# A change to a kernel

A Trainium2 kernel in raw Bass. Each change is traced through the code before it is run; then its result is given, and at the end why.

## The inputs

From the reference program:

~~~python
D_MODEL = 1024
BATCH = 1
SEQ = 1024
DEPTH = 2
DEC_BATCH = 8
DEC_SEQ = 1
PAST_LEN = 4096
PAGE_SIZE = 128
N_META = 16
N_A_LAYERS = DEPTH // 2
N_B_LAYERS = DEPTH - N_A_LAYERS
POOL_WINDOWS = (2, 4, 8, 16)
N_POOL_GROUPS = len(POOL_WINDOWS)
POOL_GROUP = D_MODEL // N_POOL_GROUPS
POOL_HIST = max(POOL_WINDOWS) - 1
N_HEADS = 8
QK_NOPE = 128
QK_ROPE = 64
V_HEAD = 128
Q_LORA = 384
KV_LORA = 256
ROPE_THETA = 10000.0
D_FF = -(-8 * D_MODEL // (3 * 256)) * 256
ALPHA = (2 * DEPTH) ** 0.25
BETA = (8 * DEPTH) ** -0.25
Q_BLOCK = 128
LN_EPS = 1e-5
RMS_EPS = 1e-6
SM_SCALE = (QK_NOPE + QK_ROPE) ** -0.5
kernel_name = "yoco_pool_mla_decoder_step"
_drawn_inputs = setup_inputs
def setup_inputs(seed: int = 0) -> dict:
    key = jax.random.key(seed)
    ks = jax.random.split(key, 24)
    n_pages = PAST_LEN // PAGE_SIZE
    n_used = DEC_BATCH * n_pages
    n_pool_pages = n_used + n_used // 4
    def nrm(k, shape, scale):
        return jax.random.normal(k, shape, jnp.float32) * scale
    page_table = jax.random.permutation(ks[5], n_pool_pages)[:n_used].reshape(DEC_BATCH, n_pages).astype(jnp.int32)
    return {
        'x_prompt': nrm(ks[0], (BATCH, SEQ, D_MODEL), 1.0),
        'x_sample': nrm(ks[1], (DEC_BATCH, DEC_SEQ, D_MODEL), 1.0),
        'state_pool': nrm(ks[2], (N_A_LAYERS, DEC_BATCH, POOL_HIST, D_MODEL), 1.0),
        'cache_ckv': nrm(ks[3], (n_pool_pages, PAGE_SIZE, KV_LORA), 1.0),
        'cache_kpe': nrm(ks[4], (n_pool_pages, PAGE_SIZE, QK_ROPE), 1.0),
        'page_table': page_table,
        'meta_tokens': nrm(ks[6], (N_META, D_MODEL), 1.0),
        'ln_g': 1.0 + nrm(ks[7], (DEPTH, 2, D_MODEL), 0.01),
        'ln_b': nrm(ks[8], (DEPTH, 2, D_MODEL), 0.01),
        'pool_w': nrm(ks[9], (N_A_LAYERS, N_POOL_GROUPS, POOL_GROUP, POOL_GROUP), POOL_GROUP ** -0.5 * BETA),
        'pool_scale': 1.0 + nrm(ks[10], (N_A_LAYERS, D_MODEL), 0.1),
        'w_gate': nrm(ks[11], (DEPTH, D_MODEL, D_FF), D_MODEL ** -0.5),
        'w_up': nrm(ks[12], (DEPTH, D_MODEL, D_FF), D_MODEL ** -0.5),
        'w_down': nrm(ks[13], (DEPTH, D_FF, D_MODEL), D_FF ** -0.5 * BETA),
        'wq_a': nrm(ks[14], (N_B_LAYERS, D_MODEL, Q_LORA), D_MODEL ** -0.5),
        'q_norm': 1.0 + nrm(ks[15], (N_B_LAYERS, Q_LORA), 0.01),
        'wq_b': nrm(ks[16], (N_B_LAYERS, Q_LORA, N_HEADS * (QK_NOPE + QK_ROPE)), Q_LORA ** -0.5),
        'wo': nrm(ks[17], (N_B_LAYERS, N_HEADS * V_HEAD, D_MODEL), (N_HEADS * V_HEAD) ** -0.5 * BETA),
        'wkv_a': nrm(ks[18], (D_MODEL, KV_LORA + QK_ROPE), D_MODEL ** -0.5),
        'kv_norm': 1.0 + nrm(ks[19], (KV_LORA,), 0.01),
        'wkv_b': nrm(ks[20], (KV_LORA, N_HEADS, QK_NOPE + V_HEAD), KV_LORA ** -0.5),
    }
def setup_inputs(seed=0):
    import zlib
    import numpy as np
    out = dict(_drawn_inputs(seed))
    spreads = {}
    factors = {'cache_ckv': 5.899,
     'cache_kpe': 8.0,
     'ln_g': 2.744,
     'ln_b': 2.685,
     'q_norm': 8.0,
     'kv_norm': 5.781}
    for name, (base, spread) in spreads.items():
        noise = np.random.default_rng([zlib.crc32(name.encode()), seed]).standard_normal(out[name].shape)
        drawn = base * np.exp(spread * noise) if base else spread * noise
        out[name] = __import__('jax').numpy.asarray(drawn.astype(out[name].dtype))
    for name, factor in factors.items():
        out[name] = (out[name] * factor).astype(out[name].dtype)
    return out
~~~

## The kernel

This version passes the check below. Parts that the changes do not touch are left out, as marked.

~~~python
from contextlib import ExitStack
import numpy as np
import concourse.bass as bass
from concourse import mybir
from concourse.alu_op_type import AluOpType as ALU
F32 = mybir.dt.float32
F32R = mybir.dt.float32r
I32 = mybir.dt.int32
ACT = mybir.ActivationFunctionType
AX = mybir.AxisListType
P = 128
BANK = 512
# ... lines 13 to 19 left out
def rope_angles(pos, half):
    inv = (ROPE_THETA ** (-np.arange(half) / half)).astype(np.float32)
    ang = (np.asarray(pos, np.float32)[:, None] * inv[None, :]).astype(np.float32).astype(np.float64)
    return np.cos(ang).astype(np.float32), np.sin(ang).astype(np.float32)
# ... lines 24 to 36 left out
def kept_constants(n_heads, n_samples, past, half, scale):
# ... lines 38 to 55 left out
    cos, sin = rope_angles([past], half)
    two = np.stack([np.tile(cos[0], 4), np.tile(np.concatenate([-sin[0], sin[0]]), 2)], 1)
# ... lines 58 to 84 left out
def rope_rows(seq, ns, nm, past, half):
    tiles = seq // P
    out = np.zeros((P, tiles + 1, 4 * half), np.float32)
    cos, sin = rope_angles(nm + np.arange(seq), half)
    all4 = np.concatenate([cos, cos, -sin, sin], 1)
    out[:, :tiles] = all4.reshape(tiles, P, 4 * half).transpose(1, 0, 2)
    cos, sin = rope_angles([past] * ns + list(range(nm)), half)
    out[:ns + nm, tiles] = np.concatenate([cos, cos, -sin, sin], 1)
    return out.reshape(P, -1)
def rope_columns(seq, nm, half, scale):
    cos, sin = rope_angles(nm + np.arange(seq), half)
    c = np.tile((cos * np.float32(scale)).T, (4, 1))
# ... lines 97 to 99 left out
class Sems:
    STAGES = ("mix", "ffn0", "att", "ffn1")
    def __init__(self, ctx, nc, tiles, steps):
# ... lines 103 to 105 left out
        every.update({n: 2 * tiles + 1 for n in ("turned", "turned_hi", "turned_lo")})
# ... lines 107 to 113 left out
    def shared(self, name):
# ... lines 115 to 117 left out
        before = self.STAGES[:self.STAGES.index(stage)]
        return rest, sum(self.totals[b].get(rest, 0) for b in before)
# ... lines 120 to 127 left out
    def __init__(self, eng, sem, base=0):
        self.eng, self.sem, self.base, self.n = eng, sem, base, 0
# ... lines 130 to 135 left out
def hi_part(act, hi, src, scale=1.0):
    return act.activation(hi, src, ACT.Copy, scale=scale)
def lo_part(dve, lo, src, hi, scale=None):
    if scale is None:
        return dve.tensor_tensor(lo, src, hi.bitcast(F32), ALU.subtract)
    return dve.scalar_tensor_tensor(out=lo, in0=src, scalar=scale, in1=hi.bitcast(F32),
                                    op0=ALU.mult, op1=ALU.subtract)
def product(pe, out, still, moving, start, stop):
    pe.matmul(out, still[0], moving[0], start=start, stop=False)
    pe.matmul(out, still[0], moving[1], start=False, stop=False)
    return pe.matmul(out, still[1], moving[0], start=False, stop=stop)
def product_tail(pe, out, still, moving, start, stop):
    pe.matmul(out, still, moving[0], start=start, stop=False)
    return pe.matmul(out, still, moving[1], start=False, stop=stop)
# ... lines 150 to 171 left out
def dve_add_unit(dve, k, ph, u, t, e, nt, scaled, chain):
# ... lines 173 to 175 left out
    ps = k.ps[:, unit_bank(2 * t + e), :]
    def add(part):
        if scaled:
            return dve.scalar_tensor_tensor(out=row, in0=row, scalar=ALPHA, in1=part, op0=ALU.mult, op1=ALU.add)
# ... lines 180 to 202 left out
def newton_rsqrt(dve, r, root, var_eps, tmp, chain):
    chain.link(dve.reciprocal(r, root))
    chain.link(dve.tensor_scalar(tmp, var_eps, r, r, ALU.mult, ALU.mult))
    chain.link(dve.tensor_scalar(tmp, tmp, -0.5, 1.5, ALU.mult, ALU.add))
    chain.link(dve.tensor_scalar(r, r, tmp, None, ALU.mult))
def dve_row_scale(dve, k, ph, t, nt, chain):
# ... lines 209 to 213 left out
    dve.tensor_scalar(k.shift[0:n, col], k.mean_var[0:n, t, 0:1], k.scale[0:n, col], -1.0,
                      ALU.mult, ALU.mult).then_inc(k.s[ph + "_scale"], 1)
# ... lines 216 to 221 left out
def pool_gain_bias(pool, k, ph, t, nt):
# ... lines 223 to 227 left out
    pool.tensor_tensor(row, row, k.gain[0:n, :], ALU.mult).then_inc(k.s[ph + "_gained"], 1)
# ... lines 229 to 263 left out
        src = k.ps[:, turn_bank(k, t, 0), 0:k.kc * nt].rearrange("p (j n) -> p j n", j=k.kc)
# ... lines 265 to 270 left out
    for n, src, hi, _ in turned_parts(k, ph, t, nt):
# ... lines 272 to 274 left out
    for n, src, hi, lo in turned_parts(k, ph, t, nt):
        dve.wait_ge(*k.s.at(ph + "_turned_hi", n + 1))
        lo_part(dve, lo, src, hi).then_inc(k.s[ph + "_turned_lo"], 1)
def pe_norm_stage(pe, k, ph, nt, units, turn, between=None):
    for step in range(k.tiles + 4):
        if step <= k.tiles:
            units(step)
        if between is not None:
# ... lines 283 to 285 left out
def act_norm_stage(act, k, ph, nt, turn, extra=None):
    for step in range(k.tiles + 4):
        if extra is not None:
# ... lines 289 to 295 left out
def dve_norm_stage(dve, k, ph, nt, turn, scaled, unit0=0, extra=None):
    chain = Chain(dve, *k.s.at(ph + "_norm_steps", 0))
    for step in range(k.tiles + 5):
        if turn and 4 <= step:
            dve_turned_lo(dve, k, ph, step - 4, nt)
        if extra is not None:
# ... lines 302 to 335 left out
def mixer_fold_gain(eng, k):
    chain = Chain(eng, k.s["pool_fold_steps"])
    eng.wait_ge(k.s["pool_w_in"], 32)
    for h in range(2):
        ins = eng.tensor_tensor(k.pool_raw[:, h:k.kc:2, :], k.pool_raw[:, h:k.kc:2, :],
                                k.pool_gain[:, :].rearrange("p (g e) -> p g e", g=4), ALU.mult)
# ... lines 342 to 353 left out
def mixer_pe(pe, k):
# ... lines 355 to 381 left out
    def unit(t, e):
        u = 2 * t + e
        if u == 0:
            pe.wait_ge(s["pool_w_lo"], 2)
        pe.wait_ge(s["pooled_lo"], 2 * t + 1 + e)
        pe_unit_free(pe, k, "mix", u)
        for g in (2 * e, 2 * e + 1):
            cols = slice((g % 2) * 256, (g % 2 + 1) * 256)
            for h in range(2):
                kc = 2 * g + h
                w = (k.pool_hi[:, kc, :], k.pool_lo[:, kc, :])
                if t < k.tiles:
                    mm = product(pe, k.ps[:, unit_bank(u), cols],
                                 (k.pooled_hi[:, t % 2, kc, :], k.pooled_lo[:, t % 2, kc, :]), w, h == 0, h == 1)
                else:
                    mm = product_tail(pe, k.ps[0:LO + nt, unit_bank(u), cols], k.pooled_tail[:, kc, 0:LO + nt],
                                      w, h == 0, h == 1)
        mm.then_inc(s["mix_unit_done"], 1)
    pool_half(0, 0)
    pool_half(0, 1)
    def units(t):
        for e in range(2):
            if t < k.tiles:
                pool_half(t + 1, e)
            unit(t, e)
# ... lines 407 to 410 left out
        src = k.ps[:, POOLED_BANKS[half], :].rearrange("p (j n) -> p j n", j=4)
        return (src, k.pooled_hi[:, t % 2, 4 * half:4 * half + 4, :], k.pooled_lo[:, t % 2, 4 * half:4 * half + 4, :])
    src = k.ps[:, POOLED_BANKS[half], 0:4 * nt].rearrange("p (j n) -> p j n", j=4)
# ... lines 414 to 460 left out
class Ffn:
# ... lines 462 to 503 left out
    def sp(self, sp):
# ... lines 505 to 520 left out
        def body(st, par):
            if isinstance(st, int) and st == 0:
                plan = [("g", 0), ("g", 1), ("g", 2)]
            elif isinstance(st, int) and st == self.steps - 1:
# ... lines 525 to 559 left out
    def weights(self, eng, st, chunk_slot, act):
# ... lines 561 to 568 left out
        elif not last:
            self.split_gate_up(eng, st, 4, 2 * st + 2, 0, act)
    def gate_up(self, pe, st, slot, p):
        k, ps = self.k, self.k.ps
# ... lines 573 to 591 left out
        k, nt, ps = self.k, self.nt, self.k.ps
# ... lines 593 to 622 left out
    def act(self, act):
# ... lines 624 to 640 left out
        def body(st, par):
# ... lines 642 to 648 left out
            if isinstance(st, int) and st == 0:
                for t in range(k.tiles + 1):
                    row = rows_of(k, t, nt)
                    act.wait_ge(*k.s.at(self.x_ph + "_turned", 17))
                    act.activation(row, row, ACT.Copy, scale=ALPHA).then_inc(self.s("x_scaled"), 1)
# ... lines 654 to 657 left out
    def dve(self, dve):
        k, nt = self.k, self.nt
        def mul(st, slot, p):
# ... lines 661 to 666 left out
            dve.tensor_tensor(k.hidden[:, g % 2, 0:b - a], k.silu[:, g % 2, 0:b - a], k.ps[:, 2 * (g % 2) + 1, 0:b - a],
                              ALU.mult).then_inc(self.s("h_mul"), 1)
# ... lines 669 to 754 left out
def latent_unit(pe, k, u):
# ... lines 756 to 765 left out
    bank = unit_bank(u)
    for kc in range(k.kc):
        hi, lo = k.lat_w(4 * (u // half) + kc // 2)
        wt = (hi[:, kc % 2, :], lo[:, kc % 2, :])
        if t < k.tiles:
            rows = slice(t * P, (t + 1) * P)
            mm = product(pe, k.ps[:, bank, 0:w], (k.xt_hi[:, kc, rows], k.xt_lo[:, kc, rows]), wt,
                         kc == 0, kc == k.kc - 1)
        else:
            mm = product_tail(pe, k.ps[0:LO + nt, bank, 0:w], k.xt_tail[:, kc, 0:LO + nt], wt,
# ... lines 776 to 799 left out
    ps = k.ps[:, u % 4, 0:LAT_BLOCKS * n].rearrange("p (b n) -> p b n", b=LAT_BLOCKS)
# ... lines 801 to 835 left out
def latent_dve(dve, k):
# ... lines 837 to 841 left out
        ps = k.ps[:, unit_bank(u), 0:w]
# ... lines 843 to 850 left out
    def finish(u):
# ... lines 852 to 860 left out
        chain.link(dve.tensor_scalar(k.lat_var[0:n, col], k.lat_ss[0:n, col], 1.0 / rms, RMS_EPS, ALU.mult, ALU.add))
        newton_rsqrt(dve, k.lat_scale[0:n, col], k.lat_root[0:n, col], k.lat_var[0:n, col], k.lat_newton[0:n, col], chain)
        ins = dve.scalar_tensor_tensor(out=out[:, 0:rms], in0=x[:, 0:rms], scalar=k.lat_scale[0:n, col],
                                       in1=gain[0:n, 0:rms], op0=ALU.mult, op1=ALU.mult)
# ... lines 865 to 869 left out
        ins = dve.tensor_tensor(out[:, r:r + 2 * h], x[:, r:r + 2 * h], table[:, 0:2 * h], ALU.mult)
        dve.tensor_tensor(k.rope_tmp[0:n, 0:h], x[:, r + h:r + 2 * h], table[:, 2 * h:3 * h], ALU.mult)
        chain.link(dve.tensor_tensor(k.rope_tmp[0:n, h:2 * h], x[:, r:r + h], table[:, 3 * h:4 * h], ALU.mult))
        chain.link(dve.tensor_tensor(out[:, r:r + 2 * h], out[:, r:r + 2 * h], k.rope_tmp[0:n, 0:2 * h], ALU.add))
        dve.tensor_copy(out[:, r + 2 * h:r + 4 * h], out[:, r:r + 2 * h]).then_inc(s["lat_ready"], 1)
    def lo(u):
        dve.wait_ge(s["lat_hi"], u + 1)
        src, hi, lo, sample = latent_parts(k, u)
        if sample is not None:
# ... lines 879 to 887 left out
                latent_split(dve, k, 4, False)
        if 1 <= step <= latent_tasks(k):
            finish(step - 1)
        if step >= 4:
            lo(step - 4)
def latent_pool(pool, k):
    pool.wait_ge(*k.s.at("ffn0_unit_done", 18 * k.ffn[0].steps))
    end = k.nm + k.seq
    for part in range(2):
        pool.memset(k.lat[:, part, 0:LAT_BLOCKS, end:k.keys].bitcast(F32), 0.0).then_inc(k.s["lat_pads"], 1)
def values_slot(h):
    return h % 3
# ... lines 900 to 929 stand in the diff
def score_pieces(k, i):
    w = k.nm + P * (i + 1)
    n = -(-w // BANK)
    if w % n:
        w = k.keys
    return n, w // n
def fills_of(i):
    blocks = [(b, b) for b in range(i + 2)]
    if i % 2:
        blocks[-1] = (i + 1, EXTRA_SLOT)
    return [blocks[a:a + 4] for a in range(0, len(blocks), 4)]
def runs_of(fill):
    runs = []
    for place, (b, slot) in enumerate(fill):
        if runs and runs[-1][1] + runs[-1][2] == slot:
            runs[-1][2] += 1
        else:
            runs.append([place, slot, 1])
# ... lines 948 to 953 left out
def heads_sp(sp, k):
# ... lines 955 to 991 left out
    sp.wait_ge(s["sq_taken"], 6 * (k.heads // 2))
def split_own(eng, k, h, act):
    s = k.s
    for n, (raw, parts) in enumerate(((k.wn_raw(h), k.wn), (k.wk_raw(h), k.wk))):
        if act:
            if n == 0:
                eng.wait_ge(*s.at("lat_raw_in%d" % (h % 2), 32 + 32 * (h // 2 + 1)))
                if h:
                    last = max(v for u, v in k.unit_no.items() if u[0] in ("qn", "kn") and u[1] == h - 1)
# ... lines 1001 to 1005 left out
def split_rotary(eng, k, j, act):
    s = k.s
    if act:
        eng.wait_ge(s["lat_raw_in%d" % (2 + j % 2)], 32 + 32 * (j // 2 + 1))
        if j:
            eng.wait_ge(s["hd_unit_done"], k.unit_no["qp", j - 1, 1] + 1)
        hi_part(eng, k.wr[:, 0], k.wr_raw(j)).then_inc(s["wr_hi"], 1)
    else:
        eng.wait_ge(s["wr_hi"], j + 1)
        lo_part(eng, k.wr[:, 1], k.wr_raw(j), k.wr[:, 0]).then_inc(s["wr_lo"], 1)
def split_values(eng, k, j, act):
    s = k.s
    if act:
        eng.wait_ge(s["wv_in"], 32 * (j + 1))
        if j:
            eng.wait_ge(s["hd_unit_done"], k.unit_no["v", j - 1, 4] + 1)
        hi_part(eng, k.wv[:, 0], k.wv_raw).then_inc(s["wv_hi"], 1)
    else:
# ... lines 1024 to 1031 stand in the diff
            split_values(eng, k, h // 2 + 1, act)
def unit_out(k, kind, h, t, bank):
    if kind == "qn":
        cols = slice(t * BANK, (t + 1) * BANK)
        return k.ps[:, bank, :], k.qn[:, h % 2, 0, cols], k.qn[:, h % 2, 1, cols]
    w = k.keys // 3
    cols = slice(t * w, (t + 1) * w)
    return k.ps[:, bank, 0:w], k.kn[:, h % 2, 0, cols], k.kn[:, h % 2, 1, cols]
def values_parts(k, j, t, bank):
    out = k.ps[:, bank, :].rearrange("p (b h e) -> p b h e", b=2, h=2)
    for h in range(2):
        v = k.v[:, :, values_slot(2 * j + h)]
# ... lines 1044 to 1051 left out
def heads_pe(pe, k):
# ... lines 1053 to 1055 left out
    def unit(kind, h, t, bank):
        out = k.ps[:, bank, :]
        if kind in ("qp", "qn"):
            if kind == "qp":
                pe.wait_ge(s["wr_lo"], h + 1)
            else:
                pe.wait_ge(s["own_w_lo"], 2 * h + 1)
            cols = slice(k.nm + t * BANK, k.nm + (t + 1) * BANK)
            w = k.wr if kind == "qp" else k.wn
            for c in range(3):
                mm = product(pe, out, [w[:, p, c, :] for p in range(2)], (k.lat[:, 0, 3 + c, cols], k.lat[:, 1, 3 + c, cols]),
                             c == 0, c == 2)
        elif kind == "kn":
            pe.wait_ge(s["own_w_lo"], 2 * h + 2)
            w0 = k.keys // 3
            cols = slice(t * w0, (t + 1) * w0)
            for c in range(2):
                mm = product(pe, out[:, 0:w0], [k.wk[:, p, c, :] for p in range(2)],
                             (k.lat[:, 0, c, cols], k.lat[:, 1, c, cols]), c == 0, c == 1)
        else:
            pe.wait_ge(s["wv_lo"], h + 1)
            for b in range(2 * t, min(2 * t + 2, 9)):
                cols = slice(0, P) if b == 0 else slice(k.nm + (b - 1) * P, k.nm + b * P)
                for c in range(2):
                    mm = product(pe, out[:, 256 * (b % 2):256 * (b % 2) + 256],
                                 (k.lat[:, 0, c, cols], k.lat[:, 1, c, cols]), [k.wv[:, p, c, :] for p in range(2)],
                                 c == 0, c == 1)
# ... lines 1083 to 1123 stand in the diff
        for c in range(3):
            pe.matmul(out[:, 16:24], k.wr_raw(j)[:, c, :], k.lat_s[:, 3 + c, :], start=c == 0, stop=c == 2)
        for h in range(2):
            for c in range(2):
                mm = pe.transpose(k.ps[:, 2, (2 * h + c) * P:(2 * h + c + 1) * P], k.wk_raw(2 * j + h)[:, c, :], k.ident)
        mm.then_inc(s["sq_done"], 1)
    def sample_latent_queries(j):
        pe.wait_ge(s["sq_taken"], 6 * j + 1)
        pe.wait_ge(s["sq_copied"], 5 * j + 5)
        for h in range(2):
            for c in range(2):
                m = 2 * h + c
                mm = pe.matmul(k.ps[:, 2, 8 * m:8 * m + 8], k.key_w[:, m, :], k.sq_nope[:, h, :], start=True, stop=True)
        mm.then_inc(s["sq_done"], 1)
    def scores(h, i):
        m = 8 * h + i
        if m == 0:
            pe.wait_ge(s["hd_unit_lo"], len(PROLOGUE))
        if i == 0:
            pe.wait_ge(s["hd_unit_lo"], max(k.unit_no["qn", h, 0], k.unit_no["kn", h, 0]) + 1)
            pe.wait_ge(s["qp_lo"], 2 * h + 2)
# ... lines 1145 to 1166 stand in the diff
        q = slice(i * P, (i + 1) * P)
        qn, kn, qp = k.qn[:, h % 2], k.kn[:, h % 2], k.qp[:, h % 2, q]
        for p in range(pieces):
            out = k.ps[:, SCORE_BANKS[i % 2] + p, 0:w]
            cols = slice(p * w, (p + 1) * w)
            product(pe, out, (qn[:, 0, q], qn[:, 1, q]), (kn[:, 0, cols], kn[:, 1, cols]), True, False)
            pe.matmul(out, qp, k.lat[:, 0, 2, cols], start=False, stop=False)
            mm = pe.matmul(out, qp, k.lat[:, 1, 2, cols], start=False, stop=True)
        mm.then_inc(s["s_done"], 1)
    def turn(m, f):
        i = m % 8
        fills = fills_of(i)
        if f >= len(fills):
            return
        if f == 0:
            pe.wait_ge(s["p_ready"], m + 1)
            if m == 1:
                pe.wait_ge(s["hd_unit_lo"], len(PROLOGUE))
        g = FILLS_BEFORE[m] + f
        if g >= 2:
            pe.wait_ge(s["pt_lo"], RUNS_BEFORE[g - 1])
        for place, (b, slot) in enumerate(fills[f]):
            c0 = 0 if b == 0 else k.nm + (b - 1) * P
            mm = pe.transpose(k.ps[:, 5 + g % 2, place * P:(place + 1) * P], k.probs[:, m % 2, c0:c0 + P], k.ident)
        mm.then_inc(s["filled"], 1)
    def values(g):
        h, gp = g // 4, g % 4
        j, m = h // 2, 2 * g + 1
        fills = fills_of(m % 8)
        last_from = 4 * (len(fills) - 1)
        pe.wait_ge(s["pt_lo"], RUNS_BEFORE[FILLS_BEFORE[m + 1] - 1])
# ... lines 1198 to 1203 stand in the diff
        for n, (b, slot) in enumerate(slots):
            if n == last_from:
                pe.wait_ge(s["pt_lo"], RUNS_BEFORE[FILLS_BEFORE[m + 1]])
            mm = product(pe, out, (v[:, 0, b, :], v[:, 1, b, :]), (k.pt[:, 0, slot, :], k.pt[:, 1, slot, :]),
                         n == 0, n == len(slots) - 1)
        mm.then_inc(s["pv_done"], 1)
    for u in PROLOGUE:
        n = k.unit_no[u[:3]]
        if n >= 6:
            pe.wait_ge(s["hd_unit_lo"], n - 5)
        unit(*u)
    for m in range(8 * k.heads + 3):
# ... lines 1216 to 1241 stand in the diff
            if h:
                act.wait_ge(s["qp_steps"], 4 * (h - 1) + 2 * t + 2)
            for a in range(4):
                b = a ^ 1
                act.activation(k.swapped[t][32 * a:32 * a + 32, :], k.ps[32 * b:32 * b + 32, bank, :], ACT.Copy)\
                   .then_inc(s["swapped"], 1)
            return
        if kind == "v":
            for src, hi, _ in values_parts(k, h, t, bank):
                hi_part(act, hi, src).then_inc(s["v_hi"], 1)
            return
        src, hi, _ = unit_out(k, kind, h, t, bank)
        hi_part(act, hi, src, k.sm_scale if kind == "qn" else 1.0).then_inc(s["hd_unit_hi"], 1)
    def rotary_query(h):
        half = h % 2
        if h >= 2:
            act.wait_ge(s["s_done"], 8 * (h - 1))
        for t in range(2):
            cols = slice(t * BANK, (t + 1) * BANK)
            rows = slice(64 * half, 64 * half + 64)
            act.wait_ge(s["qp_steps"], 4 * (h // 2) + 2 * t + 2)
            hi_part(act, k.qp[rows, half, cols], k.rotated[rows, t, :]).then_inc(s["qp_hi"], 1)
    def sample_queries(j):
# ... lines 1265 to 1271 stand in the diff
        i = m % 8
        pieces, w = score_pieces(k, i)
        act.wait_ge(s["max_done"], m + 1)
        if m >= 2:
            act.wait_ge(s["filled"], FILLS_BEFORE[m - 1])
        act.activation(k.probs[:, m % 2, 0:pieces * w].rearrange("p (c w) -> p c w", c=pieces),
                       k.ps[:, SCORE_BANKS[i % 2]:SCORE_BANKS[i % 2] + pieces, 0:w], ACT.Exp,
                       bias=k.neg_max[:, m % 2:m % 2 + 1], scale=1.0,
                       accum_out=k.row_sum[:, m % 2:m % 2 + 1]).then_inc(s["exp_done"], 1)
    def turned(m, f):
        fills = fills_of(m % 8)
        if f >= len(fills):
            return
        if f == 0 and m % 2 == 0 and m:
            act.wait_ge(s["pv_done"], m // 2)
        g = FILLS_BEFORE[m] + f
        act.wait_ge(s["filled"], g + 1)
        for place, slot, count in runs_of(fills[f]):
            src, hi, _ = turned_view(k, g, m, place, slot, count)
            hi_part(act, hi, src).then_inc(s["pt_hi"], 1)
    def out(g):
        h, gp = g // 4, g % 4
        act.wait_ge(s["pv_done"], g + 1)
        act.activation(k.ot[:, h, gp * 256:(gp + 1) * 256], k.ps[:, 7, 0:256], ACT.Copy).then_inc(s["o_copied"], 1)
    act.wait_ge(s["spilled"], 16)
    act.wait_ge(s["lat_lo"], latent_tasks(k))
    act.wait_ge(s["extra_zero"], 8)
    split_rotary(act, k, 0, True)
    split_own(act, k, 0, True)
    split_values(act, k, 0, True)
    for u in PROLOGUE:
# ... lines 1303 to 1332 stand in the diff
    src = k.ps[:, 5 + g % 2, place * P:(place + count) * P].rearrange("p (b n) -> p b n", b=count)
    return src, k.pt[:, 0, slot:slot + count, cols], k.pt[:, 1, slot:slot + count, cols]
# ... lines 1335 to 1342 stand in the diff
            cols = slice(t * BANK, (t + 1) * BANK)
            dve.wait_ge(s["swapped"], 8 * h + 4 * t + 4)
            if h:
                dve.wait_ge(s["qp_hi"], 4 * h)
            rotated = k.rotated[:, t, :]
            dve.tensor_tensor(rotated, k.ps[:, bank, :], k.rope_cols[:, 0, cols], ALU.mult).then_inc(s["hd_unit_lo"], 1)
            dve.tensor_tensor(k.swapped[t], k.swapped[t], k.rope_cols[:, 1, cols], ALU.mult).then_inc(s["qp_steps"], 1)
            dve.wait_ge(s["hd_unit_lo"], number + 1)
            dve.wait_ge(s["qp_steps"], 4 * h + 2 * t + 1)
            dve.tensor_tensor(rotated, rotated, k.swapped[t], ALU.add).then_inc(s["qp_steps"], 1)
            return
        if kind == "v":
            before = value_ops_before(k, h, t)
            parts = list(values_parts(k, h, t, bank))
            dve.wait_ge(s["v_hi"], before + len(parts))
            for n, (src, hi, lo) in enumerate(parts):
                lo_part(dve, lo, src, hi).then_inc(s["v_lo"], 1)
            dve.wait_ge(s["v_lo"], before + len(parts))
            dve.sem_inc(s["hd_unit_lo"], 1)
            return
        src, hi, lo = unit_out(k, kind, h, t, bank)
        dve.wait_ge(s["hd_unit_hi"], operands_before(number))
        lo_part(dve, lo, src, hi, k.sm_scale if kind == "qn" else None).then_inc(s["hd_unit_lo"], 1)
    def operands_before(number):
        return sum(v <= number for u, v in k.unit_no.items() if u[0] in ("qn", "kn"))
    def rotary_query(h):
        half = h % 2
        rows, others = slice(64 * half, 64 * half + 64), slice(64 - 64 * half, 128 - 64 * half)
        for t in range(2):
            cols = slice(t * BANK, (t + 1) * BANK)
            dve.wait_ge(s["qp_hi"], 2 * h + t + 1)
# ... lines 1374 to 1385 stand in the diff
        for h in range(2):
            for half in range(2):
                dve.tensor_copy(k.sq_pe_of(j, h, half), k.sq_rotated[64 * h:64 * h + 64, :]).then_inc(s["sq_taken"], 1)
    def sample_latent_queries(j):
        dve.wait_ge(s["sq_done"], 2 * j + 2)
        dve.tensor_copy(k.sq_lat_of(j), k.ps[:, 2, 0:32].rearrange("p (h m b) -> p h m b", h=2, m=2)).then_inc(s["sq_taken"], 1)
    def row_max(m):
        i = m % 8
        pieces, w = score_pieces(k, i)
        b0 = SCORE_BANKS[i % 2]
        dve.wait_ge(s["s_done"], m + 1)
        masked = pieces * w - (k.nm + P * i)
        o = KEPT.at["mask"][0]
        last = k.ps[:, b0 + pieces - 1, w - masked:w]
        dve.tensor_tensor(last, last, k.kept[:, o:o + masked], ALU.add).then_inc(s["masked"], 1)
        dve.wait_ge(s["masked"], m + 1)
        dve.tensor_reduce(k.neg_max[:, m % 2:m % 2 + 1], k.ps[:, b0:b0 + pieces, 0:w], AX.XY, ALU.max, negate=True)\
           .then_inc(s["max_done"], 1)
    def normalise(m):
        pieces, w = score_pieces(k, m % 8)
        dve.wait_ge(s["exp_done"], m + 1)
        dve.reciprocal(k.row_inv[:, m % 2:m % 2 + 1], k.row_sum[:, m % 2:m % 2 + 1]).then_inc(s["inv"], 1)
        dve.wait_ge(s["inv"], m + 1)
        p = k.probs[:, m % 2, 0:pieces * w]
        dve.tensor_scalar(p, p, k.row_inv[:, m % 2:m % 2 + 1], None, ALU.mult).then_inc(s["p_ready"], 1)
    def turned(m, f):
        fills = fills_of(m % 8)
        if f >= len(fills):
            return
        g = FILLS_BEFORE[m] + f
        dve.wait_ge(s["pt_hi"], RUNS_BEFORE[g + 1])
        for place, slot, count in runs_of(fills[f]):
            src, hi, lo = turned_view(k, g, m, place, slot, count)
            lo_part(dve, lo, src, hi).then_inc(s["pt_lo"], 1)
    dve.wait_ge(s["cols_in"], 16)
    dve.wait_ge(s["extra_zero"], 8)
    for u in PROLOGUE:
        unit(u)
        if u[:3] == ("kn", 0, 0):
            rotary_query(0)
# ... lines 1426 to 1450 stand in the diff
        pool.memset(k.pt[:, part, EXTRA_SLOT, 0:P].bitcast(F32), 0.0).then_inc(k.s["extra_zero"], 1)
        for slot in range(3):
            pool.memset(k.v[:, part, slot, 0, :].bitcast(F32), 0.0).then_inc(k.s["extra_zero"], 1)
# ... lines 1454 to 1459 stand in the diff
            split_times(pool, k, h, n, False)
CHUNKS = 8
BAND, BAND_HI, BAND_LO = 184, 56, 120
KEY_BANKS = (0, 1, 2, 7)
SCORE_BANK, VALUE_BANK, SMALL_BANK, PROB_BANK, TAIL_BANK = 3, 4, 5, 6, 7
def page_index_dve(dve, k):
    o = KEPT.at["row_in_block"][0]
    dve.wait_ge(k.s["pages_in"], 16)
    dve.wait_ge(k.s["kept_in"], 16)
    for q in range(4):
        rows = slice(32 * q, 32 * q + 32)
        dve.tensor_scalar(k.block[rows, :], k.pages[rows, q::4], float(32), k.kept[rows, o:o + 1], ALU.mult, ALU.add)\
# ... lines 1472 to 1504 left out
def decode_sp(sp, k):
# ... lines 1506 to 1508 left out
    sp.wait_ge(s["hd_unit_done"], len(k.unit_no))
# ... lines 1510 to 1518 left out
def decode_pool(pool, k):
# ... lines 1520 to 1525 left out
    pool.wait_ge(s["sq_taken"], 6 * (k.heads // 2))
# ... lines 1527 to 1541 left out
        for src, dst in ((ckv, k.cache_raw(c % 4)[:, 0:1024]), (kpe, k.cache_raw(c % 4)[:, 1024:1280])):
# ... lines 1543 to 1549 left out
def key_part(k, u_c, m):
    w = 256 if m == 2 else 512
    bank = KEY_BANKS[(3 * u_c + m) % 4]
    return k.ps[:, bank, 0:w], k.key_t[:, 0, m * 512:m * 512 + w], k.key_t[:, 1, m * 512:m * 512 + w]
# ... lines 1554 to 1556 left out
def decode_pe(pe, k):
# ... lines 1558 to 1571 left out
    def scores(b, c):
# ... lines 1573 to 1579 left out
        for m in range(3):
# ... lines 1581 to 1585 left out
            else:
                for par in range(2):
                    part = out.rearrange("p (m a n) -> p m a n", m=2, a=2)[:, :, par, :]
                    for x in (hi, lo):
                        mm = pe.matmul(part, k.band_q[:, 2 + par, win], x.rearrange("p (m n) -> p m n", m=2),
                                       start=False, stop=c == CHUNKS - 1 and par == 1 and x is lo)
# ... lines 1592 to 1604 left out
    def new_scores():
        pe.wait_ge(s["sq_taken"], 6 * (k.heads // 2))
        pe.wait_ge(s["exp_done"], 8 * k.heads)
        pe.wait_ge(s["pt_lo"], RUNS_BEFORE[FILLS_BEFORE[8 * k.heads]])
        pe.wait_ge(s["o_copied"], 4 * k.heads)
# ... lines 1610 to 1657 left out
    def step(b, par, c, keys, sc, va):
# ... lines 1659 to 1662 left out
        if sc:
            if c == 0:
                scores(b - 1, CHUNKS - 1)
            elif keys:
# ... lines 1667 to 1685 left out
def decode_act(act, k):
    s = k.s
    def step(b, par, c, keys, sc, va):
# ... lines 1689 to 1710 left out
        if c == 0 and softmax_of(b):
            act.wait_ge(s["kt_used"], 3 * CHUNKS * b)
            act.activation(k.scores_s, k.ps[0:64, SCORE_BANK, :], ACT.Copy).then_inc(s["ds_steps"], 1)
# ... lines 1714 to 1730 left out
    act.wait_ge(s["o_copied"], 4 * k.heads)
    act.wait_ge(s["band_zero"], 3)
    act.wait_ge(s["sq_taken"], 6 * (k.heads // 2))
    decode_steps(act, step)
def decode_dve(dve, k):
    s = k.s
    def step(b, par, c, keys, sc, va):
# ... lines 1738 to 1768 left out
        if c == 1 and softmax_of(b):
            dve.wait_ge(s["small"], 1 + 3 * (b - 1) + 2)
            dve.tensor_scalar(k.neg_m, k.ps[0:64, SMALL_BANK, 64:65], -1.0, None, ALU.mult).then_inc(s["neg_taken"], 1)
# ... lines 1772 to 1776 left out
        if c == 2 and output_of(b):
# ... lines 1778 to 1790 left out
            dve.tensor_scalar(rows, rows, k.sum_inv, None, ALU.mult).then_inc(s["out_norm"], 1)
# ... lines 1792 to 1810 left out
    src = k.ps[:, TAIL_BANK, 0:64].rearrange("p (h b) -> p h b", h=k.heads)
# ... lines 1812 to 1871 left out
def trunk(nc, k):
# ... lines 1873 to 1876 left out
    k.rank, k.rope, k.heads = k.kv_norm.shape[0], k.cache_kpe.shape[2], k.wkv_b.shape[1]
    k.kv_w, k.q_w = k.rank + k.rope, k.wq_a.shape[2]
    k.head_q, k.head_kv = k.wq_b.shape[2] // k.heads, k.wkv_b.shape[2]
    k.sm_scale = float(k.head_q ** -0.5)
# ... lines 1881 to 1883 left out
    with ExitStack() as ctx:
# ... lines 1885 to 1890 left out
        k.ps = ctx.enter_context(nc.psum_tensor("ps", [P, 8, BANK], F32))
# ... lines 1892 to 1897 left out
        k.split, k.plain, k.cut = split, plain, cut
# ... lines 1899 to 1956 left out
        k.qp, k.qn, k.kn = take(2, k.seq), take(2, 2, k.seq), take(2, 2, k.keys)
# ... lines 1958 to 1960 left out
        k.unit_no = unit_numbers(k)
# ... lines 1962 to 1965 left out
        k.key_w = cut(plain, 8192 + 2560, 4, P)
        k.sq_nope = cut(plain, M2 + 24, 2, 8)
        k.sq_swapped, k.sq_rotated = cut(plain, M2 + 40, 8), cut(plain, M2 + 48, 8)
# ... lines 1969 to 1973 left out
        k.sq_lat_of = lambda j: plain[:, bass.ds(QL + 64 * j, 64)].rearrange("p (h m b) -> p h m b", h=2, m=4)[:, :, 0:2, :]
# ... lines 1975 to 2074 left out
    heads = a["wkv_b"].shape[1]
# ... lines 2076 to 2101 left out
~~~

## The check

Each version is built for the chip and then run in the instruction-level simulator with its race detector on. The run must end, and the outputs must be finite and agree with the reference within bounds. A version can fail by a data race, a semaphore race, a deadlock, NaN or inf, wrong values, a read of memory that it has not written, or a refusal by the build. The simulator fills memory that was never written with NaN and refuses most reads of bytes that still belong to an earlier tile. The race detector takes semaphore waits and drains, with what follows from them, as order. Queue order serves between TensorE's matmuls and transposes, except in the row-tile case below; on another engine it does not order a compute instruction's write after an earlier compute instruction's read, whatever the distance. It also counts as data races, when nothing orders them, two engines on one PSUM bank and 32-partition quadrant, reads included; two matmuls from different row tiles of one tiling mode into one bank and quadrant; and two Pool instructions in which different Q7 cores both read or both write the same 16 partitions, the cores being counted from each operand's start partition. A wait on an engine's compute instruction covers its earlier compute instructions. Most reads of SBUF or PSUM bytes last written under another tensor's name are refused, padding included.

## Change 1, to the kernel above

~~~diff
--- before.py
+++ after.py
@@ -900,30 +900,27 @@
 PROLOGUE = [("qp", 0, 0, 0), ("qp", 0, 1, 1), ("qn", 0, 0, 2), ("kn", 0, 0, 3), ("v", 0, 0, 4), ("qn", 0, 1, 6),
             ("kn", 0, 1, 0), ("v", 0, 1, 1), ("kn", 0, 2, 2), ("v", 0, 2, 3), ("v", 0, 3, 4), ("v", 0, 4, 6)]
 EARLY, MID, LATE = 0, 1, 2
-FOR_ODD = {(1, MID): ("kn", 0, 4), (2, LATE): ("qn", 0, 4), (3, MID): ("kn", 2, 4), (3, LATE): ("kn", 1, 2),
-           (4, LATE): ("qn", 1, 2), (5, LATE): ("qp", 0, 2), (6, EARLY): ("qp", 1, 2)}
-FOR_EVEN = {(1, MID): ("kn", 0, 4), (1, LATE): ("qn", 0, 2), (2, EARLY): ("v", 0, 1), (3, EARLY): ("qn", 1, 4),
-            (3, LATE): ("kn", 1, 2), (4, LATE): ("v", 1, 2), (5, EARLY): ("v", 2, 2), (5, LATE): ("v", 3, 2),
-            (6, EARLY): ("kn", 2, 2)}
-def unit_at(k, h, n, place):
+FOR_ODD = {(1, MID): [("kn", 0, 2)], (1, LATE): [("qp", 0, 1), ("qp", 1, 4)], (2, LATE): [("qn", 0, 2)],
+           (3, EARLY): [("qn", 1, 4)], (3, LATE): [("kn", 1, 2)], (4, LATE): [("kn", 2, 2)]}
+FOR_EVEN = {(1, MID): [("kn", 0, 4)], (1, LATE): [("qn", 0, 1), ("qn", 1, 2)], (2, LATE): [("kn", 1, 4)],
+            (3, EARLY): [("v", 1, 4)], (3, LATE): [("v", 0, 2)], (4, LATE): [("v", 2, 2)], (5, LATE): [("v", 3, 2)],
+            (6, EARLY): [("kn", 2, 2)]}
+def units_at(k, h, n, place):
     if h >= k.heads:
-        return None
+        return []
     if (n, place) == (0, LATE) and h and h % 2 == 0:
-        return ("v", h // 2, 4, 4)
+        return [("v", h // 2, 4, 4)]
     if h == k.heads - 1:
-        return None
+        return []
     if h % 2 == 0:
-        kind, t, bank = FOR_ODD.get((n, place), (None, 0, 0))
-        if kind == "qp":
-            return (kind, h // 2 + 1, t, bank) if h + 2 < k.heads else None
-        return (kind, h + 1, t, bank) if kind else None
-    kind, t, bank = FOR_EVEN.get((n, place), (None, 0, 0))
-    return (kind, (h + 1) // 2 if kind == "v" else h + 1, t, bank) if kind else None
+        return [(kind, h // 2 + 1 if kind == "qp" else h + 1, t, bank) for kind, t, bank in FOR_ODD.get((n, place), [])
+                if kind != "qp" or h + 2 < k.heads]
+    return [(kind, (h + 1) // 2 if kind == "v" else h + 1, t, bank) for kind, t, bank in FOR_EVEN.get((n, place), [])]
 def unit_numbers(k):
     order = [u[:3] for u in PROLOGUE]
     for h in range(k.heads):
         for n in range(8):
-            order += [unit_at(k, h, n, place)[:3] for place in (EARLY, MID, LATE) if unit_at(k, h, n, place)]
+            order += [u[:3] for place in (EARLY, MID, LATE) for u in units_at(k, h, n, place)]
     return {u: i for i, u in enumerate(order)}
 SCORE_BANKS = (3, 0)
 EXTRA_SLOT = 8
@@ -1024,8 +1021,8 @@
         eng.wait_ge(s["wv_hi"], j + 1)
         lo_part(eng, k.wv[:, 1], k.wv_raw, k.wv[:, 0]).then_inc(s["wv_lo"], 1)
 def split_times(eng, k, h, n, act):
-    if n == 2 and h % 2 == 0 and h + 2 < k.heads:
-        split_rotary(eng, k, h // 2 + 1, act)
+    if n == 5 and h % 2 and h + 3 < k.heads:
+        split_rotary(eng, k, h // 2 + 2, act)
     if n == 7 and h + 2 < k.heads:
         split_own(eng, k, h + 2, act)
         if h % 2 == 0:
@@ -1083,41 +1080,40 @@
         mm.then_inc(s["hd_unit_done"], 1)
     def bank_left_by(h, kind, owner, t):
         pe.wait_ge(s["hd_unit_lo"], k.unit_no[kind, owner, t] + 1)
-    def placed_unit(h, n, place):
-        u = unit_at(k, h, n, place)
-        if u is None:
-            return
-        kind, owner, t, bank = u
-        if h % 2 == 0:
-            if (kind, t) == ("qn", 0):
-                bank_left_by(h, "kn", owner, 0)
-            elif (kind, t) == ("kn", 2):
-                bank_left_by(h, "qn", owner, 0)
-            elif (kind, t) == ("kn", 1):
-                pe.wait_ge(s["sq_taken"], 6 * (h // 2) + 6)
-            elif (kind, t) == ("qn", 1):
-                bank_left_by(h, "kn", owner, 1)
-            elif (kind, t) == ("qp", 0):
-                bank_left_by(h, "qn", h + 1, 1)
-            elif (kind, t) == ("qp", 1):
-                bank_left_by(h, "qp", owner, 0)
-            elif (kind, t) == ("kn", 0) and h:
-                bank_left_by(h, "v", h // 2, 4)
-        else:
-            pair = (h + 1) // 2
-            if (kind, t) == ("qn", 1):
-                bank_left_by(h, "kn", owner, 0)
-            elif (kind, t) == ("kn", 1):
-                bank_left_by(h, "qn", owner, 0)
-            elif (kind, t) == ("v", 1):
-                bank_left_by(h, "kn", h + 1, 1)
-            elif kind == "v" and t in (2, 3):
-                bank_left_by(h, "v", pair, t - 1)
-            elif (kind, t) == ("kn", 2):
-                bank_left_by(h, "v", pair, 3)
-        unit(*u)
+    def placed_units(h, n, place):
+        for u in units_at(k, h, n, place):
+            kind, owner, t, bank = u
+            if h % 2 == 0:
+                if (kind, t) == ("qp", 1):
+                    bank_left_by(h, "v", h // 2, 4)
+                elif (kind, t) == ("qn", 0):
+                    bank_left_by(h, "kn", owner, 0)
+                elif (kind, t) == ("qn", 1):
+                    bank_left_by(h, *(("qp", h // 2 + 1, 1) if h + 2 < k.heads else ("v", h // 2, 4)))
+                elif (kind, t) == ("kn", 1):
+                    bank_left_by(h, "qn", owner, 0)
+                elif (kind, t) == ("kn", 2):
+                    bank_left_by(h, "kn", owner, 1)
+            else:
+                pair = (h + 1) // 2
+                if (kind, t) == ("kn", 1):
+                    bank_left_by(h, "kn", owner, 0)
+                elif (kind, t) == ("v", 1):
+                    bank_left_by(h, "kn", h + 1, 1)
+                elif (kind, t) == ("v", 0):
+                    bank_left_by(h, "qn", h + 1, 1)
+                elif (kind, t) == ("v", 2):
+                    bank_left_by(h, "v", pair, 0)
+                elif (kind, t) == ("v", 3):
+                    bank_left_by(h, "v", pair, 2)
+                elif (kind, t) == ("kn", 2):
+                    bank_left_by(h, "v", pair, 3)
+            unit(*u)
     def sample_queries(j):
-        out = k.ps[:, 1, :]
+        pe.wait_ge(s["o_copied"], 8 * j + 1)
+        if 2 * j + 1 < k.heads:
+            bank_left_by(2 * j, "kn", 2 * j + 1, 2)
+        out = k.ps[:, 7, 256:]
         for h in range(2):
             for c in range(3):
                 pe.matmul(out[:, 8 * h:8 * h + 8], k.wn_raw(2 * j + h)[:, c, :], k.lat_s[:, 3 + c, :], start=c == 0, stop=c == 2)
@@ -1145,22 +1141,21 @@
         if i == 2:
             pe.wait_ge(s["hd_unit_lo"], k.unit_no["kn", h, 1] + 1)
         if i == 3 and h + 1 < k.heads and h % 2:
-            pe.wait_ge(s["hd_unit_lo"], k.unit_no["v", (h + 1) // 2, 0] + 1)
-        if i == 3 and h % 2 == 0:
-            pe.wait_ge(s["sq_steps"], 3 * (h // 2) + 2)
+            pe.wait_ge(s["hd_unit_lo"], k.unit_no["qn", h + 1, 0] + 1)
+        if i == 3 and h % 2 == 0 and h + 2 < k.heads:
+            pe.wait_ge(s["hd_unit_lo"], k.unit_no["qp", h // 2 + 1, 0] + 1)
         if i == 4:
             pe.wait_ge(s["hd_unit_lo"], k.unit_no["qn", h, 1] + 1)
-            if h + 1 < k.heads:
-                pe.wait_ge(s["hd_unit_lo"], k.unit_no[("qn", h + 1, 1) if h % 2 else ("kn", h + 1, 2)] + 1)
+            if h % 2 and h + 1 < k.heads:
+                pe.wait_ge(s["hd_unit_lo"], k.unit_no["v", (h + 1) // 2, 1] + 1)
+            if h % 2 == 0:
+                pe.wait_ge(s["hd_unit_lo"], k.unit_no["qn", h + 1, 1] + 1)
         if i == 5:
             pe.wait_ge(s["hd_unit_lo"], k.unit_no["kn", h, 2] + 1)
-        if i == 7 and h + 1 < k.heads:
-            if h % 2:
-                pe.wait_ge(s["hd_unit_lo"], k.unit_no["kn", h + 1, 2] + 1)
-            elif h + 2 < k.heads:
-                pe.wait_ge(s["hd_unit_lo"], k.unit_no["qp", h // 2 + 1, 1] + 1)
-            else:
-                pe.wait_ge(s["hd_unit_lo"], k.unit_no["qn", h + 1, 1] + 1)
+        if i == 7 and h % 2 == 0:
+            pe.wait_ge(s["sq_taken"], 6 * (h // 2) + 6)
+        if i == 7 and h % 2 and h + 1 < k.heads:
+            pe.wait_ge(s["hd_unit_lo"], k.unit_no["kn", h + 1, 2] + 1)
         if m >= 2:
             pe.wait_ge(s["exp_done"], m - 1)
         pieces, w = score_pieces(k, i)
@@ -1198,6 +1193,8 @@
         pe.wait_ge(s["v_lo"], value_ops_before(k, j, gp + 2 if gp < 3 else 5))
         if g:
             pe.wait_ge(s["o_copied"], g)
+        if h % 2 == 0 and gp == 1:
+            pe.wait_ge(s["sq_steps"], 3 * (h // 2) + 2)
         out = k.ps[:, 7, 0:256]
         v = k.v[:, :, values_slot(h)]
         slots = [(b, b) for b in range(2 * gp + 2)] + [(2 * gp + 2, EXTRA_SLOT)]
@@ -1216,26 +1213,24 @@
         h, n = m // 8, m % 8
         if h < k.heads:
             scores(h, n)
-            if h % 2 == 0 and n == 3:
-                sample_latent_queries(h // 2)
-        placed_unit(h, n, EARLY)
+        placed_units(h, n, EARLY)
         if n % 2 == 0 and m >= 4:
             values((m - 4) // 2)
         if 2 <= m < 8 * k.heads + 2:
             turn(m - 2, 0)
             turn(m - 2, 1)
-        placed_unit(h, n, MID)
+        placed_units(h, n, MID)
         if 2 <= m < 8 * k.heads + 2:
             turn(m - 2, 2)
-        placed_unit(h, n, LATE)
-        if h < k.heads and h % 2 == 0 and n == 1:
+        placed_units(h, n, LATE)
+        if h < k.heads and h % 2 == 0 and n == 5:
             sample_queries(h // 2)
+        if h < k.heads and h % 2 == 0 and n == 6:
+            sample_latent_queries(h // 2)
     pe.wait_ge(s["o_copied"], 4 * k.heads)
 def heads_act(act, k):
     s = k.s
     def unit(u):
-        if u is None:
-            return
         kind, h, t, bank = u
         act.wait_ge(s["hd_unit_done"], k.unit_no[u[:3]] + 1)
         if kind == "qp":
@@ -1265,7 +1260,7 @@
         act.wait_ge(s["sq_done"], 2 * j + 1)
         for a in range(4):
             b = a ^ 1
-            act.activation(k.sq_swapped[32 * a:32 * a + 32, :], k.ps[32 * b:32 * b + 32, 1, 16:24], ACT.Copy)\
+            act.activation(k.sq_swapped[32 * a:32 * a + 32, :], k.ps[32 * b:32 * b + 32, 7, 272:280], ACT.Copy)\
                .then_inc(s["sq_copied"], 1)
         act.activation(k.key_w.rearrange("p m n -> p (m n)"), k.ps[:, 2, :], ACT.Copy).then_inc(s["sq_copied"], 1)
     def exp(m):
@@ -1303,30 +1298,38 @@
         unit(u)
         if u[:3] == ("kn", 0, 0):
             rotary_query(0)
+    split_rotary(act, k, 1, True)
     split_own(act, k, 1, True)
     for m in range(8 * k.heads + 3):
         h, n = m // 8, m % 8
         turns = 2 <= m < 8 * k.heads + 2
-        if n == 1 and turns:
+        if n % 2 and turns:
             turned(m - 2, 0)
+            turned(m - 2, 1)
+        if n == 6:
+            for u in units_at(k, h, n, EARLY):
+                unit(u)
         if h < k.heads:
             exp(m)
-        unit(unit_at(k, h, n, EARLY))
+        if n != 6:
+            for u in units_at(k, h, n, EARLY):
+                unit(u)
         if n % 2 == 0 and m >= 4:
             out((m - 4) // 2)
-        if turns:
-            if n != 1:
-                turned(m - 2, 0)
+        if n % 2 == 0 and turns:
+            turned(m - 2, 0)
             turned(m - 2, 1)
-        unit(unit_at(k, h, n, MID))
+        for u in units_at(k, h, n, MID):
+            unit(u)
         if turns:
             turned(m - 2, 2)
-        unit(unit_at(k, h, n, LATE))
+        if h + 1 < k.heads and n == 0:
+            rotary_query(h + 1)
+        for u in units_at(k, h, n, LATE):
+            unit(u)
         if h < k.heads:
-            if n == 1 and h % 2 == 0:
+            if n == 5 and h % 2 == 0:
                 sample_queries(h // 2)
-            if n == 1 and h + 1 < k.heads:
-                rotary_query(h + 1)
             split_times(act, k, h, n, True)
 def turned_view(k, g, m, place, slot, count):
     cols = slice((m % 2) * P, (m % 2 + 1) * P)
@@ -1335,8 +1338,6 @@
 def heads_dve(dve, k):
     s = k.s
     def unit(u):
-        if u is None:
-            return
         kind, h, t, bank = u
         number = k.unit_no[u[:3]]
         if kind == "qp":
@@ -1374,12 +1375,12 @@
             lo_part(dve, k.qp[others, half, cols], k.rotated[rows, t, :], k.qp[rows, half, cols]).then_inc(s["qp_lo"], 1)
     def sample_queries(j):
         dve.wait_ge(s["sq_copied"], 5 * j + 4)
-        src = k.ps[:, 1, 0:16].rearrange("p (h b) -> p h b", h=2)
+        src = k.ps[:, 7, 256:272].rearrange("p (h b) -> p h b", h=2)
         dve.tensor_scalar(k.sq_nope, src, k.sm_scale, None, ALU.mult).then_inc(s["sq_taken"], 1)
         o = KEPT.at["rope_sample"][0]
         cos, sin = k.kept[:, o:o + 1], k.kept[:, o + 1:o + 2]
         dve.tensor_scalar(k.sq_swapped, k.sq_swapped, sin, k.sm_scale, ALU.mult, ALU.mult).then_inc(s["sq_steps"], 1)
-        dve.tensor_scalar(k.sq_rotated, k.ps[:, 1, 16:24], cos, k.sm_scale, ALU.mult, ALU.mult).then_inc(s["sq_steps"], 1)
+        dve.tensor_scalar(k.sq_rotated, k.ps[:, 7, 272:280], cos, k.sm_scale, ALU.mult, ALU.mult).then_inc(s["sq_steps"], 1)
         dve.wait_ge(s["sq_steps"], 3 * j + 2)
         dve.tensor_tensor(k.sq_rotated, k.sq_rotated, k.sq_swapped, ALU.add).then_inc(s["sq_steps"], 1)
         dve.wait_ge(s["sq_steps"], 3 * j + 3)
@@ -1426,25 +1427,35 @@
     for m in range(8 * k.heads + 2):
         h, n = m // 8, m % 8
         turns = m >= 2
-        if 1 <= m <= 8 * k.heads:
-            normalise(m - 1)
         if h < k.heads:
             row_max(m)
-        if h < k.heads and h % 2 == 0 and n == 3:
-            sample_latent_queries(h // 2)
-        unit(unit_at(k, h, n, EARLY))
-        if turns:
+        if m:
+            for u in units_at(k, (m - 1) // 8, (m - 1) % 8, LATE):
+                unit(u)
+        if h < k.heads and h % 2 == 0 and n == 6:
+            sample_queries(h // 2)
+        if n % 2 and turns:
             turned(m - 2, 0)
             turned(m - 2, 1)
-        unit(unit_at(k, h, n, MID))
+        if n == 6:
+            for u in units_at(k, h, n, EARLY):
+                unit(u)
+        if h < k.heads:
+            normalise(m)
+        if n != 6:
+            for u in units_at(k, h, n, EARLY):
+                unit(u)
+        if n % 2 == 0 and turns:
+            turned(m - 2, 0)
+            turned(m - 2, 1)
+        for u in units_at(k, h, n, MID):
+            unit(u)
         if turns:
             turned(m - 2, 2)
-        unit(unit_at(k, h, n, LATE))
-        if h < k.heads and n == 1:
-            if h % 2 == 0:
-                sample_queries(h // 2)
-            if h + 1 < k.heads:
-                rotary_query(h + 1)
+        if h + 1 < k.heads and n == 0:
+            rotary_query(h + 1)
+        if h < k.heads and h % 2 == 0 and n == 7:
+            sample_latent_queries(h // 2)
 def heads_pool(pool, k):
     pool.wait_ge(k.s["lat_unit_done"], latent_tasks(k))
     for part in range(2):
@@ -1454,6 +1465,7 @@
     split_rotary(pool, k, 0, False)
     split_own(pool, k, 0, False)
     split_values(pool, k, 0, False)
+    split_rotary(pool, k, 1, False)
     split_own(pool, k, 1, False)
     for h in range(k.heads):
         for n in range(8):
~~~

### Trace

1. Hunks in order.
- Unit tables: `units_at` returns lists, with new places and banks (1, 2, 4) for qp, qn, kn and v units.
- `split_times`: `split_rotary` moves to n=5 of odd heads, semaphores `wr_hi`, `wr_lo`.
- `placed_units`: new `bank_left_by` waits on `hd_unit_lo`. `sample_queries` moves from bank 1 to bank 7, columns 256 up, with waits on `o_copied` and `hd_unit_lo`.
- `scores`: new waits at i=3, 4, 7 on `hd_unit_lo` and `sq_taken`.
- `values`: new wait on `sq_steps`. The PE loop calls `sample_queries` at n=5 and `sample_latent_queries` at n=6.
- ACT: sample copies read bank 7. Turns, units and `rotary_query` are reordered, and `split_rotary` 1 is hoisted.
- DVE: bank 7 reads, and a new order of `row_max`, LATE units, `sample_queries`, turns, `normalise` and `sample_latent_queries`.
- Pool: `split_rotary(pool, k, 1, False)` is hoisted.

2. Unit order. Numbers run EARLY, MID, LATE per n. DVE takes LATE units one iteration late, but after `row_max(m)` and before EARLY of m. Head 0: kn 0 (MID, n=1), qp 0 and qp 1 (LATE, n=1, taken at m=2), qn 0 (LATE, n=2, taken at m=3), qn 1 (EARLY, n=3). The order matches the numbers, so `hd_unit_lo` counts correctly here.

3. Are score banks free when units move into them? `score_pieces` gives w=528 at i=3, so two pieces in banks 0 and 1. qp 0 lies in bank 1, and scores i=3 waits for its lo. i=4 has 656 columns in banks 3 and 4, with a wait for qn 1 in bank 4. i=7 has 1040 columns, so three pieces in banks 0, 1, 2. Bank 2 last holds the sample work, and the new line is `if i == 7 and h % 2 == 0: pe.wait_ge(s["sq_taken"], 6 * (h // 2) + 6)`. The banks are guarded; whether that last wait can be met is a separate question, for step 6.

4. Bank 7 sharing. For j=0, PE `sample_queries` at m=5 waits `o_copied` 1, given by `out(0)` in ACT at m=4. It also waits for kn (1,2), placed LATE at n=4, whose lo comes from DVE at m=5 after `row_max(5)`. That needs scores(5), issued before on PE. `values(1)` at m=6 waits `sq_steps` 2. DVE runs `sample_queries` at m=6 after `row_max(6)`, which needs `s_done` 7, already issued by PE before `values(1)`. DVE waits `sq_copied` 4, so ACT's reads are covered, and both DVE reads of bank 7 precede the second `sq_steps` increment. The Trainium skill's PSUM page says engines must be kept apart by bank and quadrant; these waits do that for bank 7. No cycle here.

5. The hoisted rotary split. ACT waits for qp (0,1) done before overwriting `wr`, and it runs after the prologue. Pool's matching lo call stands between its value split and own split 1, the same place as ACT's. Counts agree: j=1 gives `wr_hi` 2. The next call, at h=1 n=5, is j=2 on both. The reload by the SP queue is left out.

6. Can `sq_taken` reach 6 before scores(0,7)? Count it. DVE `sample_queries(0)`: `sq_nope` adds 1, and the two-by-two loop of `k.sq_pe_of` copies adds 4, so 5. The sixth increment is the one `tensor_copy` into `k.sq_lat_of(j)` in DVE `sample_latent_queries`, waiting `sq_done` 2. The total of `6 * (k.heads // 2)` waited for elsewhere agrees with six per pair.
PE issues its `sample_latent_queries(0)` at m=6, after `sample_queries` at m=5. It waits `sq_taken` 1 and `sq_copied` 5, both available by m=6 on DVE and m=5 on ACT. So `sq_done` reaches 2.
Where does DVE issue the copy? The new line is `if h < k.heads and h % 2 == 0 and n == 7: sample_latent_queries(h // 2)`, the last statement of iteration m=7.

7. Run m=7 by hand.
- PE: enters `scores(0, 7)`, i=7, h=0, and stops at `sq_taken` >= 6. The value is 5. Its matmuls, whose last one makes `s_done` 8, are behind this wait.
- DVE: finishes m=6, then the first statement of m=7 is `row_max(7)`, which begins `dve.wait_ge(s["s_done"], m + 1)`, so it waits for 8. The value is 7. The copy that raises `sq_taken` to 6 stands later on the same in-order queue.
- ACT: `exp(7)` waits `max_done` 8, also behind DVE, and no ACT line increments `sq_taken` or `s_done`.
PE needs DVE's sixth increment, and DVE needs PE's eighth `s_done`. Neither semaphore has another writer in the printed code. The old loop placed both latent calls at n=3, and DVE's call had no later score wait before it guarding the same bank. This cycle holds on every schedule.

8. A second place: value units. FOR_EVEN now puts v 1 at (3, EARLY) and v 0 at (3, LATE). DVE in `unit` waits `v_lo` for `before + len(parts)` with `before = value_ops_before(k, h, t)`. If that count goes by t, v 1 would wait for v 0's own lo operations, still behind it on DVE. The body is left out, so nothing is concluded. It would occur at m=11, after the stop of step 7.

9. Does anything stop or race before m=7? Turns: at odd n, DVE turns m-2 before `normalise(m)`, and PE's turn(m-2) needs only `p_ready` m-1, given in the preceding iterations. ACT does its odd-n turns before `exp(m)`, fed by PE after scores(m). `rotary_query(1)` at n=0 gives `qp_hi` 4, which the qp (1,0) unit needs. These close.

10. Weighing. The bank and count questions before m=7 close. The cycle between `scores(0, 7)` on PE and `row_max(7)` ahead of `sample_latent_queries(0)` on DVE is certain and first; step 8 lies later and rests on a hidden line. The forecast is that the run stops in head 0 at the eighth block, with PE waiting on `sq_taken` and DVE on `s_done`.

Verdict before the run: it deadlocks (chance of passing: 2 in 100).

### Result

The version deadlocked.

~~~text
DeadlockException: Deadlock detected!
simulate(): machine quiescent with 32 timeline(s) still parked — deadlock:
  core 0 I-11666: parked on SemWait { wait: SyncWait { sync_type: semaphore, id: 171, ant_name: Some("filled"), wait_mode: sem_ge_imm, wait_value: Some(8), wait_reg: None }, receive_overhead_ns: 8 }
  core 0 I-15157: parked on SemWait { wait: SyncWait { sync_type: semaphore, id: 142, ant_name: Some("s_done"), wait_mode: sem_ge_imm, wait_value: Some(8), wait_reg: None }, receive_overhead_ns: 7 }
[cut]
~~~

## Trying a fix

Step 7: `s_done` >= 8 is DVE's `row_max(7)`; `filled` >= 8 is ACT's `turned(5, 0)`, ahead of `exp(7)`. The rest is cut. The latent copy must precede `row_max(7)`. Step 8's order likely stalls on `v_lo` too, so v 0 and v 1 trade places.

~~~diff
--- before.py
+++ after.py
@@ -904,5 +904,5 @@
            (3, EARLY): [("qn", 1, 4)], (3, LATE): [("kn", 1, 2)], (4, LATE): [("kn", 2, 2)]}
 FOR_EVEN = {(1, MID): [("kn", 0, 4)], (1, LATE): [("qn", 0, 1), ("qn", 1, 2)], (2, LATE): [("kn", 1, 4)],
-            (3, EARLY): [("v", 1, 4)], (3, LATE): [("v", 0, 2)], (4, LATE): [("v", 2, 2)], (5, LATE): [("v", 3, 2)],
+            (3, EARLY): [("v", 0, 4)], (3, LATE): [("v", 1, 2)], (4, LATE): [("v", 2, 2)], (5, LATE): [("v", 3, 2)],
             (6, EARLY): [("kn", 2, 2)]}
 def units_at(k, h, n, place):
@@ -1099,10 +1099,10 @@
                 if (kind, t) == ("kn", 1):
                     bank_left_by(h, "kn", owner, 0)
+                elif (kind, t) == ("v", 0):
+                    bank_left_by(h, "kn", h + 1, 1)
                 elif (kind, t) == ("v", 1):
-                    bank_left_by(h, "kn", h + 1, 1)
-                elif (kind, t) == ("v", 0):
                     bank_left_by(h, "qn", h + 1, 1)
                 elif (kind, t) == ("v", 2):
-                    bank_left_by(h, "v", pair, 0)
+                    bank_left_by(h, "v", pair, 1)
                 elif (kind, t) == ("v", 3):
                     bank_left_by(h, "v", pair, 2)
@@ -1148,5 +1148,5 @@
             pe.wait_ge(s["hd_unit_lo"], k.unit_no["qn", h, 1] + 1)
             if h % 2 and h + 1 < k.heads:
-                pe.wait_ge(s["hd_unit_lo"], k.unit_no["v", (h + 1) // 2, 1] + 1)
+                pe.wait_ge(s["hd_unit_lo"], k.unit_no["v", (h + 1) // 2, 0] + 1)
             if h % 2 == 0:
                 pe.wait_ge(s["hd_unit_lo"], k.unit_no["qn", h + 1, 1] + 1)
@@ -1455,5 +1455,5 @@
         if h + 1 < k.heads and n == 0:
             rotary_query(h + 1)
-        if h < k.heads and h % 2 == 0 and n == 7:
+        if h < k.heads and h % 2 == 0 and n == 6:
             sample_latent_queries(h // 2)
 def heads_pool(pool, k):
~~~

At the end of n=6 DVE waits for `sq_done` 2, which PE gives at its own n=6 without needing `row_max(7)`; `sq_taken` then reaches 6 before `scores(0, 7)`. The value units run in order of t again, each keeping the bank and place of the table, with the three bank waits following. The printed cycles of later heads close as well. The risk left is in hidden lines: the SP reloads and the body of `value_ops_before`. Chance of passing: 80 in 100.

The patched version passed the check.

The pass confirms the cycle of step 7 and that `sq_taken` reaches 6 with the copy in n=6. The patch cures the fault; it was not run on a chip. DVE gives up delaying the wait for `sq_done` past `row_max(7)`; the start of iteration 7, before `row_max`, is the same queue position. Four waits follow the exchange of v 0 and v 1, not three: those before v 0, v 1 and v 2 in `placed_units`, and the one in `scores` at i=4 of odd heads. The exchange rests on a guess at `value_ops_before`; no run tested it alone, so its need is not proven.

## Why change 1 failed

The deciding rule comes from the code: each engine's stream is in order, and each wait needs the other engine's later instruction. Before the change no score block waited for `sq_taken`. PE waited for it in `placed_unit`, before kn 1 at n=3, behind `scores` of that block, so `row_max` could finish and DVE's copy follow. A chip would hang too; the Trainium skill's page on debugging hangs names unsatisfiable semaphore waits as a usual cause.

The trace in hindsight. The forecast was right, and steps 6 and 7 decided it by the true cause. Step 7 is incomplete for ACT: `exp(7)` does wait for `max_done` 8, but at odd n ACT runs `turned(5, 0)` first and parks on `filled` 8. Step 9 is false in "needs only `p_ready` m-1": `turn` also waits for `pt_lo` once g >= 2. Step 3 is false in "i=7 has 1040 columns": 1040 % 3 is 2, so w starts again from `k.keys`. None of these points alters the finding. Step 8 rested on a left-out body, and the runs do not settle it: the failing run stopped before m=11, and the patched version, which passed, already had v 0 ahead of v 1.

To carry over. When a change moves a producer or adds a wait for a bank's release, find the exact increment that meets the count. Then check that nothing ahead of it on its own queue waits for work behind the new wait.
